# A change to a kernel

A Trainium2 kernel in raw Bass. Each change is traced through the code before it is run; then its result is given, and at the end why.

## The inputs

From the reference program:

~~~python
D_MODEL = 1024
BATCH = 1
SEQ = 1024
DEPTH = 1
GLA_HEADS = 4
GLA_KEY_DIM = D_MODEL // 2
GLA_VALUE_DIM = D_MODEL
GLA_HEAD_K = GLA_KEY_DIM // GLA_HEADS
GLA_HEAD_V = GLA_VALUE_DIM // GLA_HEADS
GATE_RANK = 16
GATE_NORMALIZER = 16.0
CHUNK = 64
POOL_GROUPS = 4
POOL_WIDTH = D_MODEL // 2
POOL_GROUP_W = POOL_WIDTH // POOL_GROUPS
POOL_OUT_GROUP_W = D_MODEL // POOL_GROUPS
POOL_WINDOWS = (2, 4, 8, 16)
N_BRANCHES = 2
D_FF = -(-8 * D_MODEL // (3 * 256)) * 256
IN_WIDTH = 2 * GLA_KEY_DIM + 2 * GLA_VALUE_DIM + 2 * GATE_RANK + POOL_WIDTH + N_BRANCHES * D_MODEL
EPS = 1e-6
ML_HEADS = 4
ML_QK = 64
ML_V = 128
ML_CONV = 4
ML_CHUNK = 64
MLA_HEADS = 8
MLA_NOPE = 64
MLA_ROPE = 32
MLA_V = 64
MLA_Q_RANK = 256
MLA_KV_RANK = 128
ROPE_THETA = 10000.0
Q_BLOCK = 128
D_FF_2 = 4 * D_MODEL
ML_WIDTH = ML_HEADS * ML_V
MLA_WIDTH = MLA_HEADS * MLA_V
MIX_WIDTH = ML_WIDTH + MLA_WIDTH
QK_COLS = 2 * ML_HEADS * ML_QK
GATE_COLS = 2 * ML_HEADS
_drawn_inputs = setup_inputs
def setup_inputs(seed=0):
    out = dict(first_inputs(seed))
    for name, value in second_inputs(seed + 1).items():
        if name != "x":
            out[name + "_2"] = value
    return out
def setup_inputs(seed=0):
    import zlib
    import numpy as np
    out = dict(_drawn_inputs(seed))
    spreads = {}
    factors = {'b_decay_fwd': 3.6,
     'b_decay_bwd': 3.493,
     'conv_b_2': 23.009,
     'q_norm_2': 6.955,
     'kv_norm_2': 4.3,
     'ml_head_norm_2': 8.0}
    for name, (base, spread) in spreads.items():
        noise = np.random.default_rng([zlib.crc32(name.encode()), seed]).standard_normal(out[name].shape)
        drawn = base * np.exp(spread * noise) if base else spread * noise
        out[name] = jnp.asarray(drawn.astype(out[name].dtype))
    for name, factor in factors.items():
        out[name] = (out[name] * factor).astype(out[name].dtype)
    return out
~~~

## The kernel

This version passes the check below. Parts that the changes do not touch are left out, as marked.

~~~python
import itertools
from contextlib import ExitStack
import concourse.bass as bass
from concourse import mybir
ALU = mybir.AluOpType
ACT = mybir.ActivationFunctionType
AX = mybir.AxisListType
F32 = mybir.dt.float32
F32R = mybir.dt.float32r
I32 = mybir.dt.int32
BF16 = mybir.dt.bfloat16
P = 128
D = 1024
T = 1024
KT = D // P
HALF = 512
EPS = 1e-6
GH = 4
# ... lines 19 to 52 left out
IN_ALL = [t for h in range(GH) for t in ((h, 4 + h), (8 + 2 * h, 9 + 2 * h), (16 + 2 * h, 17 + 2 * h))]
# ... lines 54 to 115 left out
    for first, versions, at, free in ((0, (1, 2, 3), [order.index(r) for r in range(7)], 7),
                                      (P2, (4, 5, 6, 7), [5, 1, 2, 0, 4, 3, 6], 7)):
# ... lines 118 to 129 left out
PARTED_TO = list(itertools.accumulate(int(pr not in FULL) for pr in SEQ))
# ... lines 131 to 155 left out
SEMS = ("in_sum in_hi in_lo in_product in_first in_post t_fresh t_gained "
        "p_norm pt_out w_hi w_split unit_done sq_done sq_added norm_sum norm_mean rstd_ready hi_ready lo_ready "
        "consts_ready vec_loaded vec_t xt_tr cols_ready xt_ev x_spilled gla_loaded "
        "qk_loaded v_loaded r_loaded wup_zero z_ready vt_ready sc_ready kdt_ready kv_ready "
        "o_ready o_sum o_stored z_log vtok_ready e_ready sc_fwd kdtok_ready osq_ready r_silu o_rstd o_hi "
        "rmask_ready z_min la_ready b_step dec_ready qk_weighted sc_tile state_step o_norm o_gate "
        "o_lo wpool_loaded u_loaded yb_ready gates_sig merged_hi pool_consts pool_step "
        "pooled_ready merged_lo yb_scaled merged_ready g_again h_times y_made fin_done "
        "mla_loaded  rope_sin kr_copied vh_tok p_ready  ang_step "
        " cs_moved lat_loaded side_sq lat_sum lat_mean lat_rstd lat_normed   q_rope rs_inv mixa_lo s_stat "
        "vh_t s_ready pt_ready pv_ready gates_loaded norm_row mv_loaded "
# ... lines 167 to 169 left out
        " x_added out_t out_ev x3_turned x3_out lr_landed row_squared").split()
PAIRED = ("half_ready o_back gab_loaded  r_stored stored unit_out w_landed x_back x1_spilled").split()
LATER = {"sw_sum": ("z_log", 24), "sw_hi": ("e_ready", 32), "sw_lo": ("state_step", 56),
# ... lines 173 to 181 left out
         "latent_hi": ("in_hi", N_IN_SEQ),
         "latent_lo": ("in_lo", N_IN_SEQ),
         "q_copied": ("in_first", N_INP),
         "q_a": ("in_sum", 4 * N_INP),
         "mixm_hi": ("in_product", N_IN_SEQ),
# ... lines 187 to 192 stand in the diff
OPERANDS = (("r_loaded", 64), ("v_loaded", 64), ("qk_loaded", 128), ("o_stored", 96), ("u_loaded", 64),
            ("gla_loaded", 64), ("wpool_loaded", 16))
ODD_HEADS = (("merged_hi", 8), ("merged_lo", 8))
X1_BACK = (("sc_fwd", 4), ("sc_tile", 4), ("vt_ready", 8), ("o_ready", 8))
N_HID1 = len(PAIRS1)
# ... lines 198 to 200 left out
def two_block_kernel(nc, A, out):
    ctx = ExitStack()
    def dram(name, shape):
        return nc.dram_tensor(name, shape, F32, kind="Internal").ap()
# ... lines 205 to 215 left out
    w_down = A["w_down_2"][0].rearrange("(k p) n -> p k n", p=P)
    proj = dram("proj", (N_PROJ * P, T))
    proj2 = dram("proj2", (N_IN2 * P, T))
    o_d = dram("gla_out", (D, T))
    x_d = dram("x_feature_major", (D, T))
# ... lines 221 to 226 stand in the diff
        return t[j * P:(j + n) * P, :].rearrange("(k p) t -> p k t", p=P)
    with ctx:
        def sb(name, shape, dt=F32, c=ctx):
            return c.enter_context(nc.sbuf_tensor(name, shape, dt))
        S = {n: ctx.enter_context(nc.semaphore(n)) for n in SEMS}
        for n in PAIRED:
            S[n] = [ctx.enter_context(nc.semaphore(f"{n}{i}")) for i in range(2)]
        for n, (earlier, _) in {**LATER, **LATER_PAIRED}.items():
# ... lines 235 to 237 left out
        def count(name, *v):
            if name in ("op_landed", "x1_back"):
                return S[name][v[0]], (OPERANDS if name == "op_landed" else X1_BACK)[v[0]][1] + v[1]
            if len(v) == 2:
                return S[name][v[0]], LATER_PAIRED[name][1][v[0]] + v[1]
            return S[name], LATER[name][1] + v[0]
# ... lines 244 to 249 left out
        PS = [ctx.enter_context(nc.psum_tensor(f"ps{i}", [P, T], F32)) for i in range(4)]
# ... lines 251 to 257 left out
        ident = sb("ident", [P, P])
        ones = sb("ones", [P, P])
        maskb = sb("maskb", [P, P])
        negm = sb("negm", [P, P])
        cols = sb("cols", [P, NVEC])
        small = sb("small", [P, 64])
# ... lines 264 to 270 stand in the diff
            return bytok[:, i * C:(i + 1) * C].rearrange("p (c o) -> p c o", o=1)
        def by_tile(t):
            return t.rearrange("p (c t) -> p c t", c=C)
        with ExitStack() as s:
# ... lines 275 to 296 left out
        with ExitStack() as s:
            kT = sb("kT", [P, 8, T], F32, s)
            Vt = sb("Vt", [P, C, 8, 64], F32, s)
            x4 = sb("x4", [P, 4, T], F32, s)
# ... lines 301 to 307 left out
        def at(name, shape, kb, dt=F32):
            return nc.alloc_sbuf_tensor_at(name, shape, dt, offset=LEFT + int(kb * KB))
        LEFT = 16512
        R0 = 75.5
        ophi = [at(f"op_hi{r}", [P, 4, HALF], R0 + 16 * r, F32R) for r in range(8)]
        oplo = [at(f"op_lo{r}", [P, 4, HALF], R0 + 16 * r + 8, F32R) for r in range(8)]
        fresh = [at(f"op_raw{r}", [P, 4, HALF], R0 + 16 * r + 8) for r in range(8)]
        ophi3 = [at(f"op3_hi{r}", [P, 3, HALF], R0 + 16 * r, F32R) for r in range(8)]
        oplo3 = [at(f"op3_lo{r}", [P, 3, HALF], R0 + 16 * r + 6, F32R) for r in range(8)]
        fresh3 = [at(f"op3_raw{r}", [P, 3, HALF], R0 + 16 * r + 6) for r in range(8)]
        first_block = at("first_block", [P, 4, HALF], R0 + 112)
        s4_first, p6_first = at("sw_sum4", [P, 4 * P], R0 + 98), at("s_p6", [P, HALF], R0 + 112)
# ... lines 320 to 323 left out
        sums_at = {0: (68, R0 + 122, R0 + 120), 1: (R0 + 112, R0 + 114, R0 + 116),
                   P2: (R0 + 120, R0 + 122, R0 + 124), None: (64, 66, 68)}
        wsums_ = {q: [at(f"sw_sum{q}_{i}", [P, 4 * P], kb) for i, kb in enumerate(kbs)] for q, kbs in sums_at.items()}
        first_, u2a, u2b, u3_ = [at(f"s_{n}", [P, HALF], kb) for n, kb in
                                 (("p0", R0 + 128), ("u2", R0 + 130), ("u2_of_1", R0 + 118), ("u3", 70))]
# ... lines 329 to 331 left out
        sqa, sqb_, ssqA, ssqB = [at(n, [P, T], R0 + kb) for n, kb in
                                 (("sq_a", 32), ("sq_b", 36), ("sq_sum_a", 40), ("sq_sum_b", 28))]
        raw_in2, whi_in2, wlo_in2 = (at("w_raw_in2", [P, KT * P], R0 + 12), at("w_hi_in2", [P, KT * P], R0 + 60, F32R),
                                     at("w_lo_in2", [P, KT * P], R0 + 44, F32R))
        g1hi, g1lo = at("g1hi", [P, KT, T], R0 + 64, F32R), at("g1lo", [P, KT, T], R0 + 96, F32R)
        negg = emcol[:, 0:KT]
        sqe, ssqe = at("sq_end", [P, 2, T], R0), at("sq_sum_end", [P, T], R0 + 8)
        ytok = at("y_turned", [P, KT, C, P], R0 + 48)
        x3t = at("x_by_token", [P, C, T], R0 + 96)
        orow = at("out_rows", [P, 4, T], R0 + 80)
        mask_row = at("mask_row", [P, T], R0 + 128)
        ylast = at("y_last", [P, 2, HALF], R0 + 16)
# ... lines 344 to 350 left out
        def load_unit(sp, u, src, nk=KT, parts=None):
# ... lines 352 to 356 left out
        def head_unit(h, i):
            nk = 2 - i
            return Step(U_QKV + 2 * h + i), nk, slice(h % 4 * 2 * P, (h % 4 * 2 + nk) * P)
# ... lines 360 to 366 left out
        def split_head(pool, h, i):
# ... lines 368 to 376 left out
            pool.tensor_tensor(hi, r, ones[:, 0:1].to_broadcast([P, nk * P]), ALU.mult).then_inc(S["w_hi"], 1)
# ... lines 378 to 382 left out
        def split_unit(pool, u, nk=KT, pieces=1):
# ... lines 384 to 387 left out
            cuts = [slice(i * n, (i + 1) * n) for i in range(pieces)]
            for s in cuts:
                ins = pool.tensor_tensor(whi[:, u.par, s], raw[:, u.par, s], ones[:, 0:1].to_broadcast([P, n]), ALU.mult)
            ins.then_inc(S["w_hi"], 1)
            pool.wait_ge(S["w_hi"], u.times(1, 1))
            for s in cuts:
# ... lines 394 to 403 left out
        def mm_unit(pe, u, xhi, xlo, nk=KT, wait_k=None, pair=None, to=None, ks=None, w=None, begin=True, end=True,
                    halves=(0, 1), back=-1):
            pe.wait_ge(S["w_split"], u.times(1, 1))
            if pair is not None:
# ... lines 408 to 410 left out
            out = PS[u.par if pair is None else pair] if to is None else to
# ... lines 412 to 430 left out
        def norm_add(dve, name, k, src=None):
            m = SQ_BASE[name] + k
            sq = stage[:, m % 2, :] if src is None else src
# ... lines 434 to 453 left out
        def diagonal(dve, out, i):
            return dve.tensor_tensor(by_tile(out), ident[:, :].rearrange("p (o t) -> p o t", o=1)
                                     .to_broadcast([P, C, P]), tok(i).to_broadcast([P, C, P]), ALU.mult)
# ... lines 457 to 462 left out
        def norm_mean(dve, name, nk, ps=2):
# ... lines 464 to 468 left out
            dve.reciprocal(tok(0), tok(0)).then_inc(S["norm_mean"], 1)
# ... lines 470 to 490 left out
        def store_dve(dve, u, first, before, pair=None):
# ... lines 492 to 495 left out
            dve.tensor_tensor(stage[:, u.par, :], PS[u.par if pair is None else pair][:, :], rstd[:, :],
# ... lines 497 to 503 left out
        N0_IN2 = sum((U_IN2 + j) % 2 == 0 for j in range(N_IN2))
# ... lines 505 to 509 left out
        def start_pool(pool):
            pool.memset(ident[:, :], 0.0).then_inc(S["consts_ready"], 1)
# ... lines 512 to 515 left out
            pool.affine_select(out=ident[:, :], in_=ident[:, :], compare_op=ALU.not_equal, fill=1.0, base=0,
# ... lines 517 to 541 left out
        def turn_block(pe, c):
# ... lines 543 to 545 left out
            for k in range(KT):
                tr = pe.transpose(PS[2 + c % 2][:, k * P:(k + 1) * P], xin[:, c, k * P:(k + 1) * P], ident[:, :])
            tr.then_inc(S["xt_tr"], 1)
        def start_pe(pe):
            pe.wait_ge(S["consts_ready"], N_CONST)
            pe.wait_ge(S["norm_row"], 16)
            pe.transpose(PS[0][:, 0:KT], vrow[0:KT, :], ident[0:KT, 0:KT]).then_inc(S["vec_t"], 1)
            for c in range(6):
                turn_block(pe, c)
        def turn_vectors(pe):
            pe.wait_ge(S["vec_loaded"], 16 * (len(VEC_ROWS) - 1))
            pe.wait_ge(S["xt_ev"], C)
            pe.transpose(PS[2][:, 0:NVEC], vrow[0:NVEC, :], ident[0:NVEC, 0:NVEC]).then_inc(S["vec_t"], 1)
# ... lines 559 to 602 left out
        xin = at("xin", [P, C, T], R0 + 16)
        squares = [at(f"x_squares{i}", [P, T], R0 + kb)[:, :] for i, kb in enumerate((0, 4, 8, 12, 56, 60))]
        squares += [ssq[:, :], rstd[:, :]]
        raw_lr = at("w_raw_lr", [P, KT * 32], R0 + 49)
        w_lr = at("w_lr", [P, HALF], R0 + 50, F32R)[:, :].rearrange("p (k c) -> p k c", k=KT)
        vrow = at("vrow", [P, P], R0 + 53)
# ... lines 609 to 614 left out
        def half_lo(dve, k, b):
# ... lines 616 to 619 left out
            half = slice(b * HALF, (b + 1) * HALF)
# ... lines 621 to 626 left out
        def row_square(dve, c):
            dve.wait_ge(S["x_loaded"][c], 16)
            dve.tensor_tensor_reduce(squares[c], xin[:, c, :], xin[:, c, :], 1.0, 0.0, ALU.mult,
                                     ALU.add, bytok[:, c:c + 1]).then_inc(S["row_squared"], 1)
        def row_square_act(act, c):
            act.wait_ge(S["x_loaded"][c], 16)
            act.activation(squares[c], xin[:, c, :], ACT.Square, accum_out=bytok[:, c:c + 1])\
               .then_inc(S["norm_row"], 1)
        def row_means(dve):
            dve.wait_ge(S["row_squared"], 6)
# ... lines 637 to 639 left out
            dve.reciprocal(tok(0), tok(0)).then_inc(S["norm_mean"], 1)
# ... lines 641 to 649 left out
        def lr_load(sp):
            sp.dma_start(raw_lr.rearrange("p (k c) -> p k c", k=KT), w_in[:, :, LR0:LR0 + 32])\
              .then_inc(S["lr_landed"], 16)
        def lr_split(pool):
            w = raw_lr.rearrange("p (k c) -> p k c", k=KT)
            pool.wait_ge(S["lr_landed"], 16)
            pool.tensor_tensor(w_lr[:, :, 0:32], w, ones[:, 0:KT].rearrange("p (k c) -> p k c", c=1)
                               .to_broadcast([P, KT, 32]), ALU.mult).then_inc(S["lr_landed"], 1)
            pool.wait_ge(S["lr_landed"], 17)
            pool.tensor_tensor(w_lr[:, :, 32:64], w, w_lr[:, :, 0:32].bitcast(F32), ALU.subtract)\
                .then_inc(S["lr_landed"], 1)
# ... lines 661 to 665 left out
        def lr_half(pe, b):
            pe.wait_ge(S["lr_landed"], 18)
# ... lines 668 to 694 left out
        def in_ring(t, m):
            if m == N_IN_SEQ - 1:
                return w_end[t is wlo][:, :]
# ... lines 698 to 927 left out
        def t1_dve(dve):
            dve.wait_ge(S["xt_ev"], C)
            dve.wait_ge(S["row_squared"], 6)
# ... lines 931 to 1029 left out
        def decay(pe, h, d):
# ... lines 1031 to 1033 left out
            mm.then_inc(S["z_ready"], 1)
        def scan_mask(dve):
# ... lines 1036 to 1038 left out
            dve.memset(rmask, 1.0).then_inc(S["rmask_ready"], 1)
            dve.wait_ge(S["rmask_ready"], 1)
            r3 = rmask.rearrange("p (c t) -> p c t", c=C)
            dve.memset(r3[:, :, 0:1], 0.0).then_inc(S["rmask_ready"], 1)
# ... lines 1043 to 1051 left out
        def gate_scan(dve, h, d):
# ... lines 1053 to 1055 left out
            dve.wait_ge(S["rmask_ready"], 2)
# ... lines 1057 to 1070 left out
        def gla_sp(sp):
# ... lines 1072 to 1084 left out
            for h in range(GH):
                for i in range(MIDS):
# ... lines 1087 to 1096 left out
                    if i == 2 and h == GH - 1:
                        sp.wait_ge(S["qk_weighted"], 8 * GH)
                        sp.wait_ge(S["vt_ready"], 2 * GH)
                        sp.wait_ge(S["o_stored"], 32 * (GH - 1))
# ... lines 1101 to 1111 left out
        def wup_pool(pool):
            pool.memset(wup[:, :, :], 0.0).then_inc(S["wup_zero"], 1)
        def wup_sp(sp):
            sp.wait_ge(S["wup_zero"], 1)
# ... lines 1116 to 1118 left out
        def gla_pe(pe):
# ... lines 1120 to 1125 left out
            def turn_v(h, halves):
# ... lines 1127 to 1130 left out
                for half in halves:
# ... lines 1132 to 1138 left out
                    for c in range(4):
                        for e in range(2):
                            tr = pe.transpose(PS[2 + half][:, c * 256 + e * P:c * 256 + (e + 1) * P],
                                              gv[:, e, (4 * half + c) * P:(4 * half + c + 1) * P], ident[:, :])
                    tr.then_inc(S["vt_ready"], 1)
# ... lines 1144 to 1155 left out
            def turn_k(h, d):
# ... lines 1157 to 1161 left out
                for c in range(C):
                    tr = pe.transpose(PS[2][:, c * P:(c + 1) * P], kd[:, c * P:(c + 1) * P], ident[:, :])
                tr.then_inc(S["kdt_ready"], 1)
# ... lines 1165 to 1230 left out
        def low_o(dve, k):
            dve.wait_ge(S["o_hi"], O_ORDER.index(k) + 1)
            if k in (1, 2):
                dve.wait_ge(S["o_norm"], 4 * GH - 3)
            if k == 5:
                dve.wait_ge(S["o_lo"], O_ORDER.index(7) + 1)
            if k == 7:
                dve.wait_ge(S["o_gate"], 4 * GH)
            dve.tensor_tensor(m2lo[:, k, :], oback[k], m2hi[:, k, :].bitcast(F32), ALU.subtract)\
               .then_inc(S["o_lo"], 1)
        def gla_act(act):
# ... lines 1242 to 1246 left out
            def gate_log(h, d):
                n = 2 * h + d
                bias = col("b_decay_bwd" if d else "b_decay_fwd", h)
                act.wait_ge(S["z_ready"], n + 1)
# ... lines 1251 to 1315 left out
        def gla_dve(dve):
# ... lines 1317 to 1319 left out
            for h in range(GH):
# ... lines 1321 to 1398 left out
                dve.reciprocal(tok(0), tok(0)).then_inc(S["o_norm"], 1)
# ... lines 1400 to 1425 left out
        def merge_sp(sp):
# ... lines 1427 to 1430 left out
            for j in range(KT):
# ... lines 1432 to 1437 left out
                if j == 0:
                    sp.wait_ge(S["o_lo"], 5)
                    sp.wait_ge(S["o_gate"], 4 * GH)
# ... lines 1441 to 1450 left out
        def merge_pe(pe):
            def ya(j):
# ... lines 1453 to 1455 left out
                if j == 1:
                    pe.wait_ge(S["o_gate"], 4 * GH - 3)
                mm_unit(pe, u, m2hi, m2lo, to=ya_bank(j), ks=O_ORDER if j == 0 else None,
                        wait_k=(lambda k: pe.wait_ge(S["o_lo"], O_ORDER.index(k) + 1)) if j == 0 else None)
            def yb(j):
                pe.wait_ge(S["wpool_loaded"], 16)
                pe.wait_ge(S["pooled_ready"], j // 2 + 1)
                if j == 0:
                    pe.wait_ge(S["o_rstd"], GH)
                if j == 1:
                    pe.wait_ge(S["o_gate"], 4 * GH - 1)
# ... lines 1467 to 1480 left out
        def merge_act(act):
            for k in O_ORDER[5:]:
                act.wait_ge(S["o_gate"], 4 * GH - (2 if k == 6 else 0))
# ... lines 1484 to 1494 left out
        def merge_dve(dve):
# ... lines 1496 to 1498 left out
            dve.wait_ge(S["z_ready"], 2 * GH)
            dve.memset(ones_row[:, :], 1.0).then_inc(S["pool_consts"], 1)
            dve.memset(csb[:, 0:Z0 + 1], 0.0).then_inc(S["pool_consts"], 1)
            dve.wait_ge(S["pool_consts"], 1)
            def pool(g):
# ... lines 1504 to 1512 left out
                dve.wait_ge(S["pool_consts"], 2)
# ... lines 1514 to 1822 left out
        def gate_post(dve, p, what):
            i = p // 2
            n, t = {"22": (6, H2), "11": (0, H1), "21": (4, H1), "12": (3, H2)}[what]
            if what == "11":
                dve.wait_ge(*count("s_product", done(p, 4)))
                dve.tensor_tensor(hidden(i, 0), bank(p, 4), rstd2[:, H1], ALU.mult).then_inc(S["s_post"], 1)
# ... lines 1829 to 1836 left out
        def up_post(dve, p, what):
            i = p // 2
            n, x, at = {"22": (6, 1, 1), "11": (0, None, 2), "21": (4, 2, 3), "12": (3, 5, 4)}[what]
            if what == "11":
                dve.wait_ge(*count("s_product", done(p, 4)))
                dve.wait_ge(S["g_again"], 4 * i + at)
                dve.tensor_tensor(hidden(i, 0), bank(p, 4), hidden(i, 0), ALU.mult).then_inc(S["s_post"], 1)
# ... lines 1844 to 1854 left out
        def mean1_dve(dve):
# ... lines 1856 to 1859 left out
            dve.reciprocal(tok(0), tok(0)).then_inc(S["norm_mean"], 1)
# ... lines 1861 to 1979 left out
        def in2_weights_pool(pool, i):
            u = Step(U_IN2 + i)
            if i == 0:
                pool.wait_ge(S["w_landed"][u.par], u.landed())
                pool.tensor_tensor(whi_in2[:, :], raw_in2[:, :], ones[:, 0:1].to_broadcast([P, KT * P]), ALU.mult)\
# ... lines 1985 to 2015 left out
        def fin_means(dve):
# ... lines 2017 to 2023 left out
            dve.reciprocal(tok(1), tok(1)).then_inc(S["fin_done"], 1)
# ... lines 2025 to 2029 left out
        def fin_dve(dve, blocks):
            dve.wait_ge(S["rstd_ready"], NORM_AT["final"] + 1)
            for k in blocks:
# ... lines 2033 to 2039 left out
        IN2_ORDER = [12, 13, 14, 15, 16] + list(range(12))
        def in2_sp(sp):
            for j, t in enumerate(IN2_ORDER):
                if j == 0:
# ... lines 2044 to 2046 left out
                    continue
# ... lines 2048 to 2084 left out
        def in2_pe(pe):
            pe.wait_ge(*count("s_post", posted(P1_LAST - 1, "12")))
            for j in range(N_IN2):
# ... lines 2088 to 2093 left out
                if j == 8:
                    pe.wait_ge(S["g_step"], 2)
                    pe.wait_ge(S["rstd_ready"], NORM_AT["mix2"] + 1)
                    for w, row in enumerate((arow, mrow)):
                        for i in range(C):
                            tr = pe.transpose(PS[2][:, 32 * w + 4 * i:32 * w + 4 * i + 4],
                                              row[:, i * P:(i + 1) * P], ident[0:4, 0:4])
                    tr.then_inc(S["am_t"], 1)
# ... lines 2102 to 2188 left out
        RP = slice(64, 128)
        NOPE, RO, SW = slice(0, 64), slice(64, 96), slice(96, 128)
# ... lines 2191 to 2217 left out
        def lat_means(dve):
            for i, n in enumerate((2, 1)):
# ... lines 2220 to 2223 left out
                dve.reciprocal(tok(i), tok(i)).then_inc(S["lat_mean"], 1)
# ... lines 2225 to 2235 left out
        def gates_sp(sp):
            sp.wait_ge(S["x_spilled"], 32)
            sp.wait_ge(S["stored"][U_IN2 % 2], stored2(0))
            sp.dma_start(CSQ.bitcast(I32), A["positions_2"].to_broadcast([64, T])).then_inc(S["mla_loaded"], 16)
# ... lines 2240 to 2272 left out
        def rows_dve(dve):
# ... lines 2274 to 2279 left out
            dve.tensor_tensor(by_tile(rrow[1])[:, 1:C, :], by_tile(rrow[0])[:, 1:C, :],
                              by_tile(mrow)[:, 0:C - 1, P - 1:P].to_broadcast([4, C - 1, P]), ALU.add)\
# ... lines 2282 to 2295 left out
        ROT, VTH = x4[:, 0, :], x4[:, 3, :]
        QK_SCALE = 96.0 ** -0.5
        qT = acc
        NQ = [(2 * a + s, i) for a in range(4) for i in range(C) for s in range(2)]
        turned_p = [at(f"p_turned{n}", [P, T], kb)[:, :] for n, kb in enumerate((R0, R0 + 32, R0 + 4, R0 + 36))]
        def q_bank(h):
            return PS[h % 2 * 2]
        def mla_sp(sp):
            for h in range(8):
# ... lines 2305 to 2309 left out
                if h == 2:
                    sp.wait_ge(S["unit_done"], U_QKV)
                    sp.wait_ge(S["ang_step"], 14)
                    sp.dma_start(kT[RO, :, :], KROPE.rearrange("p (o t) -> p o t", o=1).to_broadcast([32, 8, T]))\
                      .then_inc(S["kr_copied"], 16)
        def mla_pool(pool):
# ... lines 2316 to 2318 left out
            pool.wait_ge(S["pv_ready"], 16)
# ... lines 2320 to 2325 left out
        def mla_act(act):
# ... lines 2327 to 2341 left out
                if h:
                    vt_act(act, h - 1)
            vt_act(act, 7)
            for n, (h, i) in enumerate(NQ):
# ... lines 2346 to 2378 stand in the diff
            dve.wait_ge(*count("mixa_hi", q + 1))
            dve.tensor_tensor(m2lo[:, k, t], bank, m2hi[:, k, t].bitcast(F32), ALU.subtract)\
               .then_inc(S["mixa_lo"], 1)
        def mla_dve(dve):
# ... lines 2383 to 2386 left out
            for h in range(8):
# ... lines 2388 to 2396 left out
                dve.tensor_tensor(x4[RO, 1, :], q[SW, :], ROT[SW, :], ALU.mult).then_inc(S["unit_out"][uq.par], 1)
                dve.wait_ge(S["unit_out"][uq.par], uq.nth())
                dve.wait_ge(*count("q_a", h + 1))
                dve.tensor_tensor(qT[RO, h, :], qT[RO, h, :], x4[RO, 1, :], ALU.add).then_inc(S["q_rope"], 1)
            def normalise(n):
# ... lines 2402 to 2410 stand in the diff
                N = (i + 1) * P
                dve.wait_ge(S["s_ready"], n + 1)
# ... lines 2413 to 2428 stand in the diff
                pe.wait_ge(S["unit_out"][uk.par], uk.nth())
                if h > 1:
                    pe.wait_ge(S["vh_tok"], h - 1)
                if h == 0:
                    pe.wait_ge(S["lat_rstd"], 2)
                for c in range(C):
                    tr = pe.transpose(turned_values(h)[:, c * 64:(c + 1) * 64], VTH[RP, c * P:(c + 1) * P],
                                      ident[RP, RP])
                tr.then_inc(S["vh_t"], 1)
# ... lines 2438 to 2446 left out
            def scores(n):
                h, i = NQ[n]
                N = (i + 1) * P
# ... lines 2450 to 2452 left out
                    pe.wait_ge(S["s_stat"], n - 1)
                for b in range(0, N, HALF):
                    w = min(HALF, N - b)
                    mm = pe.matmul(PS[n % 2][:, b:b + w], qT[0:96, h, i * P:(i + 1) * P],
# ... lines 2457 to 2479 stand in the diff
            pe.wait_ge(S["kr_copied"], 16)
            scores(0)
            turn_values(7)
            pe.wait_ge(S["unit_out"][par(U_QKV + 1)], Step(U_QKV + 15).nth())
# ... lines 2484 to 2499 left out
        logs = [at(f"log_weights{h}", [P, T], R0 + kb)[:, :] for h, kb in enumerate((8, 40, 12, 44))]
        qw_rows, qw = [acc[:, 4, :], acc[:, 5, :]], [acc[:, h, :] for h in range(4)]
        vTm = [kT[:, h, :] for h in range(4)]
        vtok2 = at("v_by_token", [P, 4, C, E1], R0 + 80)
        kw = [at(f"weighted_keys{h}", [P, NU, 64], R0 + kb) for h, kb in enumerate((128, 130, 0, 2))]
        state = [at(f"state{a}", [P, NU, E1], 24 + 4 * a) for a in range(2)]
        num = [at(f"numerators{i}", [P, C, E1], R0 + 64 + 4.25 * i) for i in range(2)]
        hsq = [at("num_squares", [P, C, P], R0 + 72.5)[:, :, :], by_tile(acc[:, 0, :])]
        hn = [at("h_mixed0", [P, T], 24)[:, :], at("h_mixed1", [P, T], R0 + 128)[:, :]]
        omT = [at(f"out_gate{h}", [P, T], R0 + kb)[:, :] for h, kb in enumerate((32, 36, 100, 104))]
        HS = 6
        BY_BANK = ((0, 1, 2), (3, 4, 5), (6, 7))
        UP, DOWN = slice(0, 64), slice(64, 128)
        def half_head(h):
            return (UP, DOWN)[h % 2]
# ... lines 2515 to 2520 stand in the diff
                sp.dma_start(q2[a], mq_d[a * P:(a + 1) * P, :]).then_inc(S["qk_back"], 16)
                sp.dma_start(k2[a], mq_d[(2 + a) * P:(3 + a) * P, :]).then_inc(S["qk_back"], 16)
            for i in range(2):
                sp.wait_ge(S["r_stored"][i], 16)
# ... lines 2525 to 2536 stand in the diff
        def logs_act(act, h):
            act.wait_ge(*count("logs_summed", 2 * h + 2))
            act.activation(logs[h], logs[h], ACT.Exp).then_inc(S["logs_exp"], 1)
        def query_weights_act(act, a):
# ... lines 2541 to 2550 left out
        def num_copy(act, h):
            if h >= 2:
                act.wait_ge(S["h_turned"], h - 1)
            for i, blocks in enumerate(BY_BANK):
                act.wait_ge(S["ho_ready"], 3 * h + i + 1)
                src = bank_of(3 * h + i + 1, 0)
                n = len(blocks) * E1
                bank = PS[2 + (3 * h + i + 1) // 2 % 2][:, (3 * h + i + 1) % 2 * HALF:(3 * h + i + 1) % 2 * HALF + n]
                act.activation(num[h % 2][:, blocks[0]:blocks[-1] + 1, :], bank.rearrange("p (c e) -> p c e", e=E1), ACT.Copy)\
# ... lines 2560 to 2573 left out
        def mlstm_act(act):
            vtok_act(act, 0)
            vtok_act(act, 1)
            mixa(act, 7)
# ... lines 2578 to 2598 left out
        def mlstm_pool(pool):
            pool.wait_ge(S["side_sq"], 3)
            for h in range(4):
                row = by_tile(logs[h])
                pool.wait_ge(S["r_bc_loaded"][h], 16 + 16)
                pool.tensor_tensor(row, row, acol[:, h:32:4].rearrange("p (c o) -> p c o", o=1).to_broadcast([P, C, P]),
                                   ALU.add).then_inc(S["logs_summed"], 1)
                pool.wait_ge(*count("logs_summed", 2 * h + 1))
                pool.tensor_tensor(row, row, negm[:, :].rearrange("p (o t) -> p o t", o=1).to_broadcast([P, C, P]),
# ... lines 2608 to 2627 left out
        def weighted_keys(dve, h):
            dve.wait_ge(*count("kt_turned", h // 2 + 1))
            dve.wait_ge(*count("logs_exp", h + 1))
            if h == 2:
                dve.wait_ge(S["pv_ready"], 62)
            dve.scalar_tensor_tensor(out=kw[h][:, :, :], in0=by_tile(PS[h // 2])[:, 0:NU, half_head(h)], scalar=0.125,
                                     in1=by_tile(logs[h])[:, 0:NU, P - 1:P].to_broadcast([P, NU, 64]),
# ... lines 2635 to 2655 left out
        def roots(dve, h):
# ... lines 2657 to 2661 left out
            for step in range(HS):
# ... lines 2663 to 2675 left out
                if step == 5:
                    ins = dve.reciprocal(v, v)
                ins.then_inc(S["h_step"], 1)
        def scaled(dve, h):
            dve.wait_ge(S["h_rstd"], h + 1)
            n = num[h % 2][:, :, 0:P]
            dve.tensor_tensor(n, n, tok(3 * (h % 2) + 1).to_broadcast([P, C, P]), ALU.mult)\
# ... lines 2683 to 2696 left out
        def mlstm_dve(dve):
# ... lines 2698 to 2701 left out
            mixa_low(dve, 7)
# ... lines 2703 to 2724 left out
        def turn_keys(pe, a):
# ... lines 2726 to 2728 left out
            for c in range(C):
                tr = pe.transpose(PS[a][:, c * P:(c + 1) * P], k2[a][:, c * P:(c + 1) * P], ident[:, :])
            tr.then_inc(S["kt_turned"], 1)
        def turn_v(pe, h):
            pe.wait_ge(S["mv_loaded"], 64)
# ... lines 2734 to 2740 stand in the diff
                tr = pe.transpose(turned_at(h)[:, c * P:(c + 1) * P], vTm[h][:, c * P:(c + 1) * P], ident[:, :])
            tr.then_inc(S["mv_t"], 1)
        def weight_scores(pe, a):
            for s in range(2):
                if a == 0:
# ... lines 2746 to 2748 left out
            for c in range(C):
                b = slice(c * P, (c + 1) * P)
# ... lines 2751 to 2768 left out
        def numerators(pe, h):
# ... lines 2770 to 2772 left out
            for i, blocks in enumerate(BY_BANK):
# ... lines 2774 to 2778 left out
                for c in blocks:
                    b = slice(c * P, (c + 1) * P)
                    out = bank_of(piece + 1, c - blocks[0])
# ... lines 2782 to 2786 left out
        def turn_out(pe, h):
# ... lines 2788 to 2794 left out
            for c in range(C):
                tr = pe.transpose(turned_out(h)[:, c * P:(c + 1) * P], num[h % 2][:, c, 0:P], ident[:, :])
            tr.then_inc(S["h_turned"], 1)
# ... lines 2798 to 2814 left out
        HT = (slice(0, HALF), slice(HALF, T))
# ... lines 2816 to 2819 left out
        xrh = [at("x_back_first", [P, KT, HALF], R0 + 112), at("x_back_last", [P, KT, HALF], R0 + 96)]
        sq_ring = [[at(f"sq_first{i}", [P, HALF], R0 + 128 + 2 * i) for i in range(2)],
                   [at(f"sq_last{i}", [P, HALF], R0 + 48 + 2 * i) for i in range(2)]]
        xt = [[stage[:, i, HALF:T] for i in range(2)],
              [at(f"x_turned{i}", [P, HALF], R0 + kb)[:, :] for i, kb in enumerate((32, 34, 36, 38, 52, 54, 0, 126))]]
        def step_of(t, n):
            return KT * t + n
        def wo2_sp(sp):
            for n, (j, t) in enumerate(TILES2):
                if n < 2:
                    continue
# ... lines 2831 to 2889 left out
        def x3_turn(pe, t, n):
# ... lines 2891 to 2894 left out
            for c in range(4):
                a = t * HALF + c * P
                tr = pe.transpose(PS[3][:, m % 2 * HALF + c * P:m % 2 * HALF + (c + 1) * P],
                                  acc[:, XO[t][n], a:a + P], ident[:, :])
            tr.then_inc(S["x3_turned"], 1)
        def wo2_act(act):
            def tile(n):
# ... lines 2902 to 2906 left out
                if t is None:
                    norm_square(act, "post_mix", j, PS[u.par][:, :])
                    a = slice(0, T)
# ... lines 2910 to 2978 left out
            act.activation(p6_first[:, :], bank(P2, 6), ACT.Copy).then_inc(S["b_hi"], 1)
            parted_hi(act, 6)
            norm_root(act, "mlp", rstd2[:, :])
        def wo2_dve(dve):
# ... lines 2983 to 2988 left out
            def mean(t):
                n = NORM_AT[PM[t]] + 1
                c = slice(4 * t, 4 * t + 4)
# ... lines 2992 to 2996 left out
                dve.reciprocal(tok(0)[:, c, :], tok(0)[:, c, :]).then_inc(S["norm_mean"], 1)
                dve.wait_ge(S["norm_mean"], 3 * n - 1)
                dve.tensor_tensor(by_tile(ssq[:, :])[:, c, :],
                                  ident[:, :].rearrange("p (o t) -> p o t", o=1).to_broadcast([P, 4, P]),
                                  tok(0)[:, c, :].to_broadcast([P, 4, P]), ALU.mult).then_inc(S["norm_mean"], 1)
# ... lines 3002 to 3088 left out
        def bank(p, r):
# ... lines 3090 to 3202 left out
        def product_fp32(pe, m):
# ... lines 3204 to 3220 left out
            for k in range(n):
                mm = pe.matmul(bank(p, r), wt[:, k * P:(k + 1) * P], x[:, k, :], start=(k == 0 and r not in (4, 5)),
# ... lines 3223 to 3271 left out
        def first_act(act, p):
# ... lines 3273 to 3275 left out
            act.activation(first_[:, :], bank(p, 0), ACT.Copy).then_inc(S["s_first"], 1)
        def post_u2(dve, p):
# ... lines 3278 to 3281 left out
            dve.tensor_tensor(u2_of(p)[:, :], bank(p, 1), first_[:, :], ALU.add).then_inc(S["s_post"], 1)
        def post_u3(dve, p):
# ... lines 3284 to 3287 left out
            dve.tensor_tensor(u3_[:, :], bank(p, 2), u2_of(p)[:, :], ALU.add).then_inc(S["s_post"], 1)
        def post_sum(dve, p, what, out):
# ... lines 3290 to 3294 left out
            dve.tensor_tensor(out, bank(p, r), u[:, :], ALU.add).then_inc(S["s_post"], 1)
# ... lines 3296 to 3538 left out
        def output_dve(dve, p):
# ... lines 3540 to 3549 left out
            def post(r, tile, half, at_pre):
# ... lines 3551 to 3554 left out
                dve.tensor_tensor(a, bank(p, r), a, ALU.add).then_inc(S["s_post"], 1)
# ... lines 3556 to 3594 left out
            if fresh_sum:
                dve.wait_ge(*count("s_product", done(p, 4)))
                dve.tensor_copy(acc[:, n1, H1], bank(p, 4)).then_inc(S["s_post"], 1)
# ... lines 3598 to 3648 left out
        def end_turn(pe, n):
# ... lines 3650 to 3655 left out
            for c in range(C):
                tr = pe.transpose(PS[n % 2][:, c * P:(c + 1) * P], src[:, c * P:(c + 1) * P], ident[:, :])
            tr.then_inc(S["out_t"], 1)
# ... lines 3659 to 3692 left out
        def end_turn_block(pe, i):
# ... lines 3694 to 3697 left out
            for c in range(4):
                tr = pe.transpose(PS[b][:, (4 * h + c) * P:(4 * h + c + 1) * P],
                                  block_gained(i)[:, c * P:(c + 1) * P], ident[:, :])
            tr.then_inc(S["out_t"], 1)
# ... lines 3702 to 3720 left out
        def end_scale(dve, h):
# ... lines 3722 to 3727 left out
            dve.reciprocal(s, s).then_inc(S["norm_mean"], 1)
# ... lines 3729 to 3869 left out
~~~

## The check

Each version is built for the chip and then run in the instruction-level simulator with its race detector on. The run must end, and the outputs must be finite and agree with the reference within bounds. A version can fail by a data race, a semaphore race, a deadlock, NaN or inf, wrong values, a read of memory that it has not written, or a refusal by the build. The simulator fills memory that was never written with NaN and refuses most reads of bytes that still belong to an earlier tile.

## Change 1, to the kernel above

~~~diff
--- before.py
+++ after.py
@@ -187,6 +187,9 @@
          "mixa_hi": ("in_post", len(IN_POST)),
          "y_scaled": ("t_fresh", 4),
          "h_squared": ("t_gained", 1),
+         "pt_high_out": ("z_ready", 2 * GH),
+         "e_turned": ("rmask_ready", 2), "e_inverse": ("wup_zero", 1), "o_weighed": ("row_squared", 6),
+         "e_stored": ("lr_landed", 18), "e_landed": ("pool_consts", 2),
          "x3_last_spilled": ("mv_loaded", 64)}
 LATER_PAIRED = {"sw_landed": ("gab_loaded", (128, 128)), "hid_stored": ("o_back", (80, 16)),
                 "x3_back": ("half_ready", (8, 8)), "x3_spilled": ("x1_spilled", (64, 64))}
@@ -221,6 +224,7 @@
     x2_d = dram("x_block2", (D, T))
     x3_d = dram("x_after_mixer2", (D, T))
     r_d = dram("mlstm_log_weights", (2 * 4, T))
+    e_d = dram("attention_inverse_sums", (8, P))
     mq_d = dram("mlstm_q_k", (4 * P, T))
     hid_d = dram("hidden2", (CH2 * 7 * 4 * P, HALF))
     def tile_of(t, j, n=1):
@@ -264,7 +268,7 @@
         emcol = sb("emcol", [P, 32])
         bytok = sb("bytok", [P, 6 * C])
         gg = sb("gg", [P, KT])
-        sb("to_whole_lines", [P, 120])
+        esum = sb("exponential_sums", [P, 120])
         def col(name, k):
             return cols[:, VEC[name] + k:VEC[name] + k + 1]
         def tok(i):
@@ -2346,33 +2350,62 @@
                 N = (i + 1) * P
                 act.wait_ge(S["s_stat"], n + 1)
                 act.activation(x4[:, n % 4, 0:N], x4[:, n % 4, 0:N], ACT.Exp, bias=sm(n, 0), scale=-1.0,
-                               accum_out=sm(n, 1)).then_inc(S["p_ready"], 1)
+                               accum_out=e_sum(n)).then_inc(S["p_ready"], 1)
                 if n:
-                    pt_copy(act, n - 1)
-                if n % 16 == 11:
-                    mixa(act, 2 * (n // 16))
-                if n % 16 == 3 and n > 16:
-                    mixa(act, 2 * (n // 16) - 1)
+                    low_copy(act, n - 1)
+                if n in WEIGH:
+                    mixa(act, WEIGH[n])
                 if n in (36, 40, 44, 48):
                     logs_act(act, (n - 36) // 4)
                 if n in (56, 58):
                     query_weights_act(act, (n - 56) // 2)
-            pt_copy(act, 63)
+            low_copy(act, 63)
         def sm(n, what):
             c = 40 + 3 * (n % 4) + what
             return small[:, c:c + 1]
-        def pt_copy(act, n):
+        def e_sum(n):
+            c = 8 * (n // 8 % 2) + 4 * (n % 2) + n % 8 // 2
+            return sm(n, 1) if n >= LAST8 else esum[:, c:c + 1]
+        def cuts(n):
             N = (NQ[n][1] + 1) * P
-            act.wait_ge(S["pt_ready"], n + 1)
+            if N > HALF:
+                return slice(0, HALF), slice(HALF, N)
+            return (slice(0, N), None) if n % 2 == 0 else (None, slice(HALF, HALF + N))
+        def place(n):
+            return HALF if NQ[n][1] < 4 and n % 2 else 0
+        LOW_OUT = list(itertools.accumulate(int(cuts(n)[0] is not None) for n in range(64)))
+        HIGH_OUT = list(itertools.accumulate(int(cuts(n)[1] is not None) for n in range(64)))
+        PIECES = list(itertools.accumulate(sum(c is not None for c in cuts(n)) for n in range(64)))
+        def low_copy(act, n):
+            s = cuts(n)[0]
+            if s is None:
+                return
+            act.wait_ge(S["pt_ready"], PIECES[n] - (cuts(n)[1] is not None))
             if n >= 4:
                 act.wait_ge(S["pv_ready"], n - 3)
-            act.activation(turned_p[n % 4][:, 0:N], PS[2][:, 0:N], ACT.Copy).then_inc(S["pt_out"], 1)
+            act.activation(turned_p[n % 4][:, s], PS[2][:, s], ACT.Copy).then_inc(S["pt_out"], 1)
+        def high_copy(dve, n):
+            s = cuts(n)[1]
+            if s is None:
+                return
+            dve.wait_ge(S["pt_ready"], PIECES[n])
+            if n >= 4:
+                dve.wait_ge(S["pv_ready"], n - 3)
+            dve.tensor_copy(turned_p[n % 4][:, s], PS[2][:, s]).then_inc(S["pt_high_out"], 1)
         def half_of(q):
             t = slice(q % 2 * HALF, q % 2 * HALF + HALF)
             return 4 + q // 2, t, PS[3][:, t]
+        e_row = at("inverse_sums", [P, P], R0 + 62)[0:8, :]
+        e_rows = at("inverse_sums_by_row", [P, HALF], R0 + 30)[:, :]
+        e_turned_at = PS[2][0:8, T - P:T]
+        LAST8 = 56
+        WEIGH = {8 * q + (14 if q % 2 else 13): q for q in range(7)}
         def mixa(act, q):
             k, t, bank = half_of(q)
-            act.wait_ge(S["pv_ready"], 8 * (q + 1))
+            if q < 7:
+                act.wait_ge(*count("o_weighed", q + 1))
+            else:
+                act.wait_ge(S["pv_ready"], 8 * (q + 1))
             act.activation(m2hi[:, k, t], bank, ACT.Copy).then_inc(S["mixa_hi"], 1)
         def mixa_low(dve, q):
             k, t, bank = half_of(q)
@@ -2402,9 +2435,19 @@
                 N = (NQ[n][1] + 1) * P
                 dve.wait_ge(S["p_ready"], n + 1)
                 dve.reciprocal(sm(n, 2), sm(n, 1)).then_inc(S["rs_inv"], 1)
-                dve.wait_ge(S["rs_inv"], n + 1)
+                dve.wait_ge(S["rs_inv"], n + 1 - LAST8)
                 dve.tensor_scalar(x4[:, n % 4, 0:N], x4[:, n % 4, 0:N], sm(n, 2), None, ALU.mult)\
                    .then_inc(S["p_norm"], 1)
+            def inverses(q):
+                dve.wait_ge(*count("e_turned", q + 1))
+                if q:
+                    dve.wait_ge(*count("e_stored", 16 * q))
+                dve.reciprocal(e_row, e_turned_at).then_inc(S["e_inverse"], 1)
+            def weigh(q):
+                bank = half_of(q)[2]
+                dve.wait_ge(S["pv_ready"], 8 * (q + 1))
+                dve.wait_ge(*count("e_landed", 32 * (q + 1)))
+                dve.tensor_tensor(bank, bank, e_rows, ALU.mult).then_inc(S["o_weighed"], 1)
             dve.wait_ge(S["ml_consts"], 3)
             dve.wait_ge(S["q_rope"], 8)
             for n, (h, i) in enumerate(NQ):
@@ -2413,16 +2456,22 @@
                 if n == 3:
                     dve.wait_ge(S["vh_t"], 8)
                 if n >= 4:
-                    dve.wait_ge(S["pt_ready"], n - 3)
+                    dve.wait_ge(S["pt_ready"], PIECES[n - 4])
                 dve.tensor_tensor_reduce(x4[:, n % 4, 0:N], PS[n % 2][:, 0:N], mask_row[:, T - N:T], -QK_SCALE, BIG,
                                          ALU.add, ALU.min, sm(n, 0)).then_inc(S["s_stat"], 1)
-                if n:
+                if n >= 2:
+                    high_copy(dve, n - 2)
+                if n > LAST8:
                     normalise(n - 1)
-                if n % 16 == 12:
-                    mixa_low(dve, 2 * (n // 16))
-                if n % 16 == 4 and n > 16:
-                    mixa_low(dve, 2 * (n // 16) - 1)
+                if n % 8 == 3 and n > 3:
+                    inverses(n // 8 - 1)
+                if n in WEIGH:
+                    weigh(WEIGH[n])
+                if n - 2 in WEIGH:
+                    mixa_low(dve, WEIGH[n - 2])
+            high_copy(dve, 62)
             normalise(63)
+            high_copy(dve, 63)
         def mla_pe(pe):
             def turn_values(h):
                 uk = Step(U_QKV + 2 * h + 1)
@@ -2457,23 +2506,43 @@
                                    kT[0:96, h, b:b + w], start=True, stop=True)
                 mm.then_inc(S["s_ready"], 1)
             def turn(n):
-                pe.wait_ge(S["p_norm"], n + 1)
-                if n:
-                    pe.wait_ge(S["pt_out"], n)
-                for j in range(NQ[n][1] + 1):
-                    tr = pe.transpose(PS[2][:, j * P:(j + 1) * P], x4[:, n % 4, j * P:(j + 1) * P], ident[:, :])
-                tr.then_inc(S["pt_ready"], 1)
+                if n >= LAST8:
+                    pe.wait_ge(S["p_norm"], n + 1 - LAST8)
+                else:
+                    pe.wait_ge(S["p_ready"], n + 1)
+                blocks = range(NQ[n][1] + 1)
+                for low in (True, False):
+                    if cuts(n)[not low] is None:
+                        continue
+                    if n:
+                        if low:
+                            pe.wait_ge(S["pt_out"], LOW_OUT[n - 1])
+                        else:
+                            pe.wait_ge(*count("pt_high_out", HIGH_OUT[n - 1]))
+                            if n >= 10:
+                                pe.wait_ge(*count("e_inverse", (n - 2) // 8))
+                            if n % 8 == 1 and n > 1:
+                                turn_sums(n // 8 - 1)
+                    for j in [j for j in blocks if place(n) or (j < 4) == low]:
+                        tr = pe.transpose(PS[2][:, place(n) + j * P:place(n) + (j + 1) * P],
+                                          x4[:, n % 4, j * P:(j + 1) * P], ident[:, :])
+                    tr.then_inc(S["pt_ready"], 1)
+            def turn_sums(q):
+                c = 8 * (q % 2)
+                pe.transpose(e_turned_at, esum[:, c:c + 8], ident[:, :]).then_inc(S["e_turned"], 1)
             def values(m):
                 a, i = m // C, m % C
                 if m == 0:
                     pe.wait_ge(S["vh_tok"], 8)
                 if a and i in (0, 4):
                     pe.wait_ge(S["mixa_lo"], 2 * a - (1, 0)[i // 4])
-                pe.wait_ge(S["pt_out"], 2 * m + 2)
+                pe.wait_ge(S["pt_out"], LOW_OUT[2 * m + 1])
+                pe.wait_ge(*count("pt_high_out", HIGH_OUT[2 * m + 1]))
                 for j in range(i + 1):
                     for s in range(2):
+                        c = place(2 * m + s) + j * P
                         mm = pe.matmul(PS[3][64 * s:64 * s + 64, i * P:(i + 1) * P], Vt[:, j, 2 * a + s, :],
-                                       turned_p[(2 * m + s) % 4][:, j * P:(j + 1) * P], start=(j == 0), stop=(j == i))
+                                       turned_p[(2 * m + s) % 4][:, c:c + P], start=(j == 0), stop=(j == i))
                         if j == i:
                             mm.then_inc(S["pv_ready"], 1)
             pe.wait_ge(S["unit_out"][par(U_QKV)], Step(U_QKV + 12).nth())
@@ -2515,6 +2584,17 @@
         def bank_of(piece, i):
             b = 2 * (piece // 2 % 2) + piece % 2
             return PS[2 + b // 2][:, b % 2 * HALF + i * E1:b % 2 * HALF + (i + 1) * E1]
+        def inverse_rows(sp, q):
+            sp.wait_ge(*count("e_inverse", q + 1))
+            if q:
+                sp.wait_ge(*count("e_landed", 32 * q))
+            sp.dma_start(e_d[:, :], e_row).then_inc(S["e_stored"], 16)
+            sp.wait_ge(*count("e_stored", 16 * (q + 1)))
+            if q:
+                sp.wait_ge(*count("o_weighed", q))
+            for s in range(2):
+                rows = e_d[4 * s:4 * s + 4, :].rearrange("(o r) t -> o (r t)", o=1)
+                sp.dma_start(e_rows[64 * s:64 * s + 64, :], rows.to_broadcast([64, HALF])).then_inc(S["e_landed"], 16)
         def mlstm_sp(sp):
             sp.wait_ge(S["mq_stored"], 64)
             for a in range(2):
@@ -2525,12 +2605,16 @@
             sp.wait_ge(S["unit_done"], U_WO2)
             for h in range(4):
                 sp.dma_start(logs[h], r_d[h:h + 1, :].to_broadcast([P, T])).then_inc(S["r_bc_loaded"][h], 16)
+            for q in range(5):
+                inverse_rows(sp, q)
             sp.wait_ge(S["s_ready"], 48)
             for h in range(4):
                 sp.dma_start(qw_rows[h // 2][half_head(h), P:T], r_d[4 + h:5 + h, P:T].to_broadcast([64, T - P]))\
                   .then_inc(S["qw_loaded"], 16)
             for h in range(4):
                 sp.dma_start(vTm[h], proj2[(4 + h) * P:(5 + h) * P, :]).then_inc(S["mv_loaded"], 16)
+            for q in range(5, 7):
+                inverse_rows(sp, q)
             sp.wait_ge(S["pv_ready"], 64)
             for h in range(4):
                 sp.dma_start(omT[h], proj2[(8 + h) * P:(9 + h) * P, :]).then_inc(S["r_bc_loaded"][h], 16)
@@ -2734,7 +2818,8 @@
             if h < 2:
                 pe.wait_ge(*count("kw_made", 2 * h + 2))
             if h == 2:
-                pe.wait_ge(S["pt_out"], 64)
+                pe.wait_ge(S["pt_out"], LOW_OUT[63])
+                pe.wait_ge(*count("pt_high_out", HIGH_OUT[63]))
             if h == 3:
                 pe.wait_ge(S["mixa_lo"], 8)
             for c in range(C):
~~~

### Trace

**Step 1. Hunks in order.**
- LATER gains pt_high_out (z_ready, 8), e_turned (rmask_ready, 2), e_inverse (wup_zero, 1), o_weighed (row_squared, 6), e_stored (lr_landed, 18), e_landed (pool_consts, 2).
- New DRAM `e_d` (8, P). The filler [P,120] becomes `esum`.
- mla_act: `accum_out=e_sum(n)`, low_copy, and mixa placed by WEIGH.
- Helpers cuts, place, LOW_OUT, HIGH_OUT, PIECES, high_copy. New `e_row` (R0+62), `e_rows` (R0+30), `e_turned_at` = PS[2][0:8, 896:1024].
- mla_dve: `rs_inv` rebased by 56; inverses, weigh and high_copy added.
- mla_pe: turn split by bank, turn_sums added, values reads at `place`.
- mlstm_sp: inverse_rows for q 0..4, then 5..6. The turn_v h==2 wait becomes two.

**Step 2. Are the sums complete and correctly indexed?** n = 16a+2i+s, so c = 8(q%2)+4s+i%4 with q = n//8. n=0..7 fill columns 0,4,1,5,2,6,3,7. n=8 gives 8, n=55 gives 7, and n≥56 uses sm(n,1). turn_sums(0) runs in turn(9), after `pe.wait_ge(S["p_ready"], n + 1)` = 10, so all eight columns are written. turn_sums(6) runs at n=57, under p_norm ≥ 2, and reads columns 0..7 from n=48..55. Can exp(16) overwrite column 0 before turn_sums(0) reads it? It needs s_stat 17, whose reduce waits for pt_ready PIECES[12], which PE reaches later. Ordered.

**Step 3. Transpose legality and layout.** The input is [128,8], the identity [128,128] and the output [8,128] fp32 in one bank. Row 4s+i%4 holds one head and block, and its column is the query. `e_d[4*s:4*s+4]` flattened to 512 columns is broadcast onto partitions 64s..64s+63. values writes PS[3][64s.., i*P..], with i%4 blocks inside half q%2. The layouts match. weigh has one PSUM input and one SBUF input with an fp32 output, so it is legal.

**Step 4. Bank PS[2] high: does the DVE reciprocal collide with PE?** The Trainium skill's PSUM page makes even disjoint columns of one bank collide across engines. turn(9) waits for HIGH_OUT[8], then issues turn_sums(0) and its own high block at 512:640. DVE at n=11 runs `high_copy(dve, n - 2)` = 9 first, which waits for PIECES[9], so both PE writes are complete. turn(10) high waits for e_inverse (10-2)//8 = 1. At q=1: turn(17) writes, DVE n=19 copies 17 and inverts; turn(18) is low only, and turn(19) waits for 2. At q=6: turn(57), DVE 59, and turn(58) high waits for 7. The reciprocal has the bank to itself each time.

**Step 5. Ordinary copies.** n=0: low, PIECES 1. n=1: high, 2, columns 512:640. n=8: both. The low wait is PIECES[n] minus one when a high piece follows. PE low waits for LOW_OUT[n-1] and high for HIGH_OUT[n-1], so a bank is read before it is rewritten. ACT reads bank 0 and DVE bank 1. Reuse of turned_p[n%4] waits for pv_ready n-3, the increment of values on n-4. values reads `c = place(...) + j*P`: for n=1, 512, where high_copy wrote; for n=9, 0..640, written by both engines and covered by both waits.

**Step 6. x4 and the statistics.** Reduce n rewrites x4[n%4] and sm(n,0) after PIECES[n-4], the last piece, so the exp and every transpose of n-4 are over. Normalise runs for 56..63: `if n > LAST8` gives 56..62, then 63. rs_inv reaches 1..8 against n+1-56; PE waits for 1..8.

**Step 7. Can the engines lock?** turn(10) needs DVE iteration 11, hence scores(11). The old turn(n) already needed normalise(n), in DVE iteration n+1, so scores(n+1) had to come before turn(n). The new edge has the same reach. values(m) now needs high_copy(2m+1) in iteration 2m+3, thus scores(2m+3); the old one needed only iteration 2m+2. The PE main loop is left out; with values(m) following turn(2m+2) this holds, because that turn already follows scores(2m+3). The tail: high_copy(62) precedes normalise(63), so turn(63) high gets its bank, and high_copy(63) follows.

**Step 8. weigh, mixa and reuse of PS[3].** WEIGH is 13, 22, 29, 38, 45, 54, 61 for q = 0..6. DVE 13 waits for pv_ready 8 (m=0..3) and e_landed 32. ACT 13 waits for o_weighed 1; DVE 15 runs mixa_low(0). values(8) waits for mixa_lo 1 before rewriting that bank. m=12 needs 2, supplied at DVE 24, before turn(26). m=28 needs 6, supplied at DVE 56, before turn(58). q=6 is lowered at 63. q=7 keeps its pv_ready 64 wait and was normalised beforehand. No half is missed or weighed twice.

**Step 9. The DMA chain.** inverse_rows(q) waits for e_inverse q+1 and e_landed 32q, so e_d is not overwritten under its readers. The store is awaited in full at 16(q+1), as the skill's DMA page demands for a dependent DMA. Loading waits for o_weighed q, so e_rows is free. DVE's next reciprocal waits for e_stored 16q. Two loads share e_landed, but only the full 32 is awaited. SP order: q=4 needs DVE 43 and o_weighed 4 (DVE 38), and serves weigh at 45. s_ready 48 follows, then q=5 needs DVE 51 and serves 54. q=6 needs 59 and serves 61. No cycle appears.

**Step 10. Reused semaphores.** z_ready counts 2·GH decays = 8. rmask_ready shows two increments, wup_zero one, row_squared six; lr_landed makes 16+1+1 = 18 and pool_consts two. Every printed earlier wait on them belongs to the first block. The passing X1_BACK and x3_back also build on bases of 4 and 8.

pt_out now ends at 4·12 = 48. `LOW_OUT[63]` equals that, and the wait at turn_v is adapted. Whether an unseen line still expects 64 from pt_out, p_norm or rs_inv is not printed.

**Step 11. Addresses.** e_rows takes R0+30..32 and e_row R0+62..62.5. turned_p holds R0..8 and 32..40, logs 8..16 and 40..48, num starts at 64. whi_in2 held 60..64, but it belongs to the first in2 unit, consumed before attention. The places of q2 and k2, loaded by this time, are left out, so this overlap cannot be excluded on the page. Both choices fit the printed gaps.

**Step 12. Weighing.** No printed line gives a certain fault. The riskiest new access is the DVE reciprocal of PS[2][0:8, 896:1024] beside PE transposes into that bank. It is closed by the preceding `high_copy(dve, n - 2)` and by the PE wait on `count("e_inverse", (n - 2) // 8)`. What remains is unseen: an overlap at R0+30 or R0+62, or a stale final count. The forecast is a pass.

Verdict before the run: it passes the check (chance of passing: 72 in 100).

### Result

The version passed the check. It also gave the right result on a Trainium2 chip.

## Why change 1 passed

A near version failed with a data race:

~~~text
PsumBankConflict: PSUM bank conflict (core 0): DVE READ(ps2) and the earlier PE WRITE(ps2) both use PSUM bank 5, partitions 0-31, and nothing orders them: the earlier instruction is PE instruction #7243 and engine DVE is only synchronized with PE instructions through #7242.
Prior Instruction I-15222 :  PE Matmult out=[dt.float32@ps2_set+896:[[1024, 8], [1, 128]]] in=[dt.float32@ident_set:[[128, 128], [1, 128]], dt.float32@exponential_sums_set:[[120, 128], [1, 8]]] start_tensor_calc=True stop_tensor_calc=True is_transpose=True tile_size=(128, 32) tile_position=(0, 0)  update:S[rmask_ready]++1
[cut]
~~~

From that version to this one:

~~~diff
--- before.py
+++ after.py
@@ -2522,10 +2522,10 @@
                             if n >= 10:
                                 pe.wait_ge(*count("e_inverse", (n - 2) // 8))
+                            if n % 8 == 1 and n > 1:
+                                turn_sums(n // 8 - 1)
                     for j in [j for j in blocks if place(n) or (j < 4) == low]:
                         tr = pe.transpose(PS[2][:, place(n) + j * P:place(n) + (j + 1) * P],
                                           x4[:, n % 4, j * P:(j + 1) * P], ident[:, :])
                     tr.then_inc(S["pt_ready"], 1)
-                if n % 8 == 1 and n > 1:
-                    turn_sums(n // 8 - 1)
             def turn_sums(q):
                 c = 8 * (q % 2)
~~~

The easiest place to break is the high half of PS[2]. There `turn_sums` writes columns 896 to 1023 on PE, while DVE reads the same bank in `high_copy` and the reciprocal.

In this version `turn_sums(n // 8 - 1)` stands before the high block's transposes, and `tr.then_inc(S["pt_ready"], 1)` follows both. The skill's TensorE page states that MATMULs, which include transposes, complete in program order. So DVE's `dve.wait_ge(S["pt_ready"], PIECES[n])` in `high_copy(dve, 9)` covers the sums' transpose too. PE's later high writes are held by `pe.wait_ge(*count("e_inverse", (n - 2) // 8))`.

The near version called `turn_sums` after that increment. The message names its transpose of `exponential_sums` to `ps2_set+896`, PE instruction #7243, with DVE synchronized only through #7242. The message names only a DVE read of ps2; the read is likely `high_copy` of the same n, released by the preceding `pt_ready` increment. The reciprocal has its own `e_turned` wait.

The deciding rule is in the message and on the skill's PSUM page: two engines in one bank and quadrant need an order, even at disjoint columns. That page reports such collisions as an error on trn2. The near version on a chip: not run.

The trace in hindsight. The forecast was right. Step 4 decided it: turn(9) issues `turn_sums(0)` and then its high block, and the `PIECES[9]` wait leaves both writes complete. It did not spell out that the order of these two calls carries the proof.

Recounted: `LOW_OUT[63]` is 48, WEIGH gives 13, 22, 29, 38, 45, 54, 61, and turn(58) waits for 7.

Steps 7 and 8 rested on the left-out PE loop, and step 11 on left-out addresses of q2 and k2 and on when whi_in2 is consumed. The pass settles for the simulator that no deadlock, stale final count or harmful overlap at R0+30 or R0+62 arises. The chip run gave the right result.

To carry over. When a PE write is added to a PSUM bank and quadrant that another engine reads, check that it is issued before the matmul or transpose whose increment releases that reader, or that a wait orders the write and the read, even if the columns are disjoint and the write has its own semaphore for its own consumer.
